# Reordering the query and key projections of the forgetting-attention pairs, with their PSUM banks and the waits of the first score block

A Trainium2 kernel in raw Bass, reviewed for correctness before it was run.

## The reference

~~~python
import jax
import jax.numpy as jnp
from jax import lax
import numpy as np
D_MODEL = 1024
BATCH = 1
SEQ = 1024
DEPTH = 1
CHUNK = 64
Q_BLOCK = 128
FOX_HEAD_DIM = 64
FOX_WIDTH = D_MODEL // 2
FOX_HEADS = FOX_WIDTH // FOX_HEAD_DIM
MLSTM_HEAD_DIM = 128
MLSTM_WIDTH = D_MODEL - FOX_WIDTH
MLSTM_HEADS = MLSTM_WIDTH // MLSTM_HEAD_DIM
MIX_WIDTH = FOX_WIDTH + MLSTM_WIDTH
CONV_WIDTH = 4
D_FF = 2816
N_MOD = 9
EPS = 1e-6
IN_SIZES = (FOX_WIDTH, FOX_WIDTH, FOX_WIDTH, FOX_HEADS,
            MLSTM_WIDTH, MLSTM_WIDTH, MLSTM_WIDTH, MLSTM_WIDTH, MLSTM_HEADS, MLSTM_HEADS)
IN_COLS = sum(IN_SIZES)
kernel_name = 'hymba_fox_mlstm_macaron_adaln'
def _split_points(sizes):
    pts, acc = [], 0
    for s in sizes[:-1]:
        acc += s
        pts.append(acc)
    return pts
def rms_normalize(x):
    xf = x.astype(jnp.float32)
    y = xf * lax.rsqrt(jnp.mean(xf * xf, axis=-1, keepdims=True) + EPS)
    return y.astype(x.dtype)
def modulate(h, shift, scale):
    return h * (1 + scale[:, None, :]) + shift[:, None, :]
def swiglu(h, w_in, w_out):
    g, u = jnp.split(h @ w_in, 2, axis=-1)
    return (jax.nn.silu(g) * u) @ w_out
def to_heads(t, n_heads):
    b, s, _ = t.shape
    return t.reshape(b, s, n_heads, -1).transpose(0, 2, 1, 3)
def from_heads(t):
    b, h, s, d = t.shape
    return t.transpose(0, 2, 1, 3).reshape(b, s, h * d)
def causal_depthwise_conv(x, w, b):
    ch = x.shape[-1]
    y = lax.conv_general_dilated(
        x, w[:, None, :], window_strides=(1,), padding=[(CONV_WIDTH - 1, 0)],
        dimension_numbers=('NWC', 'WIO', 'NWC'), feature_group_count=ch)
    return y + b
def forgetting_attention(q, k, v, log_f):
    b, h, s, dh = q.shape
    nb = s // Q_BLOCK
    cum = jnp.cumsum(log_f, axis=-1)
    kpos = jnp.arange(s)
    qb = q.reshape(b, h, nb, Q_BLOCK, dh).transpose(2, 0, 1, 3, 4)
    cb = cum.reshape(b, h, nb, Q_BLOCK).transpose(2, 0, 1, 3)
    qpos = kpos.reshape(nb, Q_BLOCK)
    scale = dh ** -0.5
    def block(args):
        q_i, c_i, pos_i = args
        logits = jnp.einsum('bhqd,bhkd->bhqk', q_i, k).astype(jnp.float32) * scale
        logits = logits + c_i[..., :, None] - cum[..., None, :]
        logits = jnp.where(pos_i[:, None] >= kpos[None, :], logits, -jnp.inf)
        p = jax.nn.softmax(logits, axis=-1)
        return jnp.einsum('bhqk,bhkd->bhqd', p.astype(v.dtype), v)
    out = lax.map(block, (qb, cb, qpos))
    return out.transpose(1, 2, 0, 3, 4).reshape(b, h, s, dh)
def mlstm_chunkwise(q, k, v, i_pre, log_f):
    b, h, s, dh = q.shape
    nc = s // CHUNK
    f32 = jnp.float32
    qc = q.astype(f32).reshape(b, h, nc, CHUNK, dh)
    kc = (k.astype(f32) * dh ** -0.5).reshape(b, h, nc, CHUNK, dh)
    vc = v.astype(f32).reshape(b, h, nc, CHUNK, dh)
    ic = i_pre.reshape(b, h, nc, CHUNK)
    a = jnp.cumsum(log_f.reshape(b, h, nc, CHUNK), axis=-1)
    g = a[..., -1]
    w_end = g[..., None] - a + ic
    def step(carry, xs):
        c_mat, n_vec, m = carry
        k_j, v_j, w_j, g_j = xs
        m_new = jnp.maximum(g_j + m, jnp.max(w_j, axis=-1))
        decay = jnp.exp(g_j + m - m_new)
        wt = jnp.exp(w_j - m_new[..., None])
        c_new = decay[..., None, None] * c_mat + jnp.einsum('bhl,bhld,bhle->bhde', wt, v_j, k_j)
        n_new = decay[..., None] * n_vec + jnp.einsum('bhl,bhle->bhe', wt, k_j)
        return (c_new, n_new, m_new), (c_mat, n_vec, m)
    init = (jnp.zeros((b, h, dh, dh), f32), jnp.zeros((b, h, dh), f32), jnp.zeros((b, h), f32))
    xs = (kc.transpose(2, 0, 1, 3, 4), vc.transpose(2, 0, 1, 3, 4),
          w_end.transpose(2, 0, 1, 3), g.transpose(2, 0, 1))
    _, (c_st, n_st, m_st) = lax.scan(step, init, xs)
    c_st = c_st.transpose(1, 2, 0, 3, 4)
    n_st = n_st.transpose(1, 2, 0, 3)
    m_st = m_st.transpose(1, 2, 0)
    causal = jnp.tril(jnp.ones((CHUNK, CHUNK), dtype=bool))
    d_log = a[..., :, None] - a[..., None, :] + ic[..., None, :]
    d_log = jnp.where(causal, d_log, -jnp.inf)
    inter = a + m_st[..., None]
    m_t = jnp.maximum(inter, jnp.max(d_log, axis=-1))
    p = jnp.exp(d_log - m_t[..., None])
    inter_w = jnp.exp(inter - m_t)
    scores = jnp.einsum('bhntd,bhnsd->bhnts', qc, kc) * p
    num = (jnp.einsum('bhnts,bhnsd->bhntd', scores, vc)
           + inter_w[..., None] * jnp.einsum('bhnde,bhnte->bhntd', c_st, qc))
    den = scores.sum(-1) + inter_w * jnp.einsum('bhne,bhnte->bhnt', n_st, qc)
    out = num / jnp.maximum(jnp.abs(den), jnp.exp(-m_t))[..., None]
    return out.reshape(b, h, s, dh)
def hybrid_mixer(h, w_in, b_fox_f, b_m_i, b_m_f, w_conv, b_conv, g_mhn, w_out):
    b, s, _ = h.shape
    f32 = jnp.float32
    proj = h @ w_in
    fq, fk, fv, ff, mq, mk, mv, mo, mi, mf = jnp.split(proj, _split_points(IN_SIZES), axis=-1)
    log_f_a = jax.nn.log_sigmoid((ff + b_fox_f).astype(f32)).transpose(0, 2, 1)
    y_a = from_heads(forgetting_attention(to_heads(fq, FOX_HEADS), to_heads(fk, FOX_HEADS),
                                          to_heads(fv, FOX_HEADS), log_f_a))
    qk = jax.nn.silu(causal_depthwise_conv(jnp.concatenate([mq, mk], axis=-1), w_conv, b_conv))
    mq_c, mk_c = jnp.split(qk, 2, axis=-1)
    i_pre = (mi + b_m_i).astype(f32).transpose(0, 2, 1)
    log_f_b = jax.nn.log_sigmoid((mf + b_m_f).astype(f32)).transpose(0, 2, 1)
    h_b = mlstm_chunkwise(to_heads(mq_c, MLSTM_HEADS), to_heads(mk_c, MLSTM_HEADS),
                          to_heads(mv, MLSTM_HEADS), i_pre, log_f_b)
    h_b = rms_normalize(h_b.transpose(0, 2, 1, 3)) * g_mhn.reshape(MLSTM_HEADS, MLSTM_HEAD_DIM).astype(f32)
    y_b = jax.nn.sigmoid(mo) * h_b.reshape(b, s, MLSTM_WIDTH).astype(h.dtype)
    return jnp.concatenate([y_a, y_b], axis=-1) @ w_out
def setup_inputs(seed: int = 0) -> dict:
    key = jax.random.key(seed)
    ks = jax.random.split(key, 20)
    f32 = jnp.float32
    def dense(k, shape, fan_in):
        return jax.random.normal(k, shape, f32) * fan_in ** -0.5
    def small(k, shape, s=0.02):
        return jax.random.normal(k, shape, f32) * s
    L = DEPTH
    return {
        'x': jax.random.normal(ks[0], (BATCH, SEQ, D_MODEL), f32),
        'c': jax.random.normal(ks[1], (BATCH, D_MODEL), f32),
        'w_ada': dense(ks[2], (L, D_MODEL, N_MOD * D_MODEL), D_MODEL),
        'b_ada': small(ks[3], (L, N_MOD * D_MODEL)),
        'w_ffn1_in': dense(ks[4], (L, D_MODEL, 2 * D_FF), D_MODEL),
        'w_ffn1_out': dense(ks[5], (L, D_FF, D_MODEL), D_FF),
        'w_mix_in': dense(ks[6], (L, D_MODEL, IN_COLS), D_MODEL),
        'b_fox_f': jnp.linspace(1.0, 5.0, FOX_HEADS, dtype=f32)[None] + small(ks[7], (L, FOX_HEADS), 0.1),
        'b_m_i': small(ks[8], (L, MLSTM_HEADS), 0.1),
        'b_m_f': jnp.linspace(3.0, 6.0, MLSTM_HEADS, dtype=f32)[None] + small(ks[9], (L, MLSTM_HEADS), 0.1),
        'w_conv': dense(ks[10], (L, CONV_WIDTH, 2 * MLSTM_WIDTH), CONV_WIDTH),
        'b_conv': small(ks[11], (L, 2 * MLSTM_WIDTH)),
        'g_mhn': 1.0 + small(ks[12], (L, MLSTM_WIDTH)),
        'w_mix_out': dense(ks[13], (L, MIX_WIDTH, D_MODEL), MIX_WIDTH),
        'w_ffn2_in': dense(ks[14], (L, D_MODEL, 2 * D_FF), D_MODEL),
        'w_ffn2_out': dense(ks[15], (L, D_FF, D_MODEL), D_FF),
        'g_final': 1.0 + small(ks[16], (D_MODEL,)),
    }
def reference(x, c, w_ada, b_ada, w_ffn1_in, w_ffn1_out, w_mix_in, b_fox_f, b_m_i, b_m_f,
              w_conv, b_conv, g_mhn, w_mix_out, w_ffn2_in, w_ffn2_out, g_final):
    c_act = jax.nn.silu(c)
    for layer in range(DEPTH):
        mod = c_act @ w_ada[layer] + b_ada[layer]
        (sh1, sc1, gt1, sh2, sc2, gt2, sh3, sc3, gt3) = jnp.split(mod, N_MOD, axis=-1)
        h = modulate(rms_normalize(x), sh1, sc1)
        x = x + 0.5 * gt1[:, None, :] * swiglu(h, w_ffn1_in[layer], w_ffn1_out[layer])
        h = modulate(rms_normalize(x), sh2, sc2)
        y = hybrid_mixer(h, w_mix_in[layer], b_fox_f[layer], b_m_i[layer], b_m_f[layer],
                         w_conv[layer], b_conv[layer], g_mhn[layer], w_mix_out[layer])
        x = x + gt2[:, None, :] * y
        h = modulate(rms_normalize(x), sh3, sc3)
        x = x + 0.5 * gt3[:, None, :] * swiglu(h, w_ffn2_in[layer], w_ffn2_out[layer])
    return rms_normalize(x) * g_final
_drawn_inputs = setup_inputs
def setup_inputs(seed=0):
    import zlib
    import numpy as np
    out = dict(_drawn_inputs(seed))
    spreads = {}
    factors = {'b_m_i': 64.0, 'b_conv': 8.0, 'g_mhn': 24.86, 'g_final': 2.836}
    for name, (base, spread) in spreads.items():
        noise = np.random.default_rng([zlib.crc32(name.encode()), seed]).standard_normal(out[name].shape)
        drawn = base * np.exp(spread * noise) if base else spread * noise
        out[name] = jnp.asarray(drawn.astype(out[name].dtype))
    for name, factor in factors.items():
        out[name] = (out[name] * factor).astype(out[name].dtype)
    return out
~~~

## The kernel before

This version passed the check below.

Parts that the change does not touch are left out, as marked.

~~~python
import math
from collections import namedtuple
from contextlib import ExitStack
import concourse.bass as bass
from concourse import mybir
F32 = mybir.dt.float32
F32R = mybir.dt.float32r
BF16 = mybir.dt.bfloat16
ALU = mybir.AluOpType
ACT = mybir.ActivationFunctionType
AX = mybir.AxisListType
P = 128
BANK = 512
EPS = 1e-6
NEG = -1e30
Part = namedtuple("Part", "sync gpsimd scalar vector tensor")
class Core:
    X, H_HI, H_LO = 0, 32, 64
    T2_LO, T1_HI, T2_HI, T4_HI = 0, 8, 16, 24
    W_RAW = (96, 140)
    RING_A, RING_B = 112, 156
    T1_LO, T4_LO = 124, 132
    G, U, ADA, SMALL, S_TEMP = 172, 180, 188, 199, 203.125
    ADA_RING, LEAD_ACC, START_JUNK, START_XN = 32, 140, 203.125, 188
    OPS, A_STAGE, W_STAGE = (140, 156), 96, 64
    T_LOW, T_HIGH = 192, 172
    TMP, XN_A, GATE, SHIFT = 122.25, 126.25, 130.25, 134.25
    SCALE1, XN_B, XN_T, JUNK = 188, 199.125, 172, 203.125
    def __init__(self, nc, ctx, x):
# ... lines 30 to 41 left out
        self.bank = ctx.enter_context(nc.psum_tensor("bank", [P, 8, BANK], F32))
        self.mod_rows = nc.dram_tensor("mod_rows", (9 * self.D,), F32, kind="Internal").ap()
    def sb(self, name, shape, dt=F32, ctx=None):
        return (ctx or self.ctx).enter_context(self.nc.sbuf_tensor(name, shape, dt))
    def at(self, name, shape, kb, dt=F32):
        return self.nc.alloc_sbuf_tensor_at(name, shape, dt, offset=self.origin + int(kb * 1024))
    def kept_sem(self, name):
        return self.spent.pop() if self.spent else self.nc.alloc_semaphore(name=name)
# ... lines 50 to 59 left out
class Norm:
# ... lines 61 to 166 left out
    def halve_act(self, act, t, hv):
        for half in range(2):
            turned, to = self._turned(t, half), hv.tile(t, half)
# ... lines 170 to 177 left out
    def halve_dve(self, dve, t, hv, stored):
        for half in range(2):
# ... lines 180 to 184 left out
            if t >= 4:
# ... lines 186 to 189 left out
                else:
# ... lines 191 to 194 left out
                    b12 = hv.tile(t, 0)
# ... lines 196 to 209 left out
class HalvedInput:
    OF = {"p1": "b11", "p2": "b21", "p3": "b22", "p6": "t2", "p7": "t3", "p5": "t1", "p4": "t4"}
    OPS = tuple(OF.values())
# ... lines 213 to 302 left out
class InWeights:
    N, R = 14, 7
    FIRST = ("p1", "p2", "p3", "p6", "p7", "p5", "p4")
    LATER = ("p1", "p2", "p6", "p7", "p5", "p3", "p4")
    SECOND = ("p1", "p5", "p2", "p6", "p7", "p3", "p4")
    SUM = {"p5": 1, "p7": 3, "p6": 5, "p3": 7}
# ... lines 309 to 405 left out
class FfnBuffers:
    def __init__(self, core, w_ada):
        c, KD, D = core, core.KD, core.D
        M = w_ada.shape[2] // D
# ... lines 410 to 453 left out
class Start:
    BY_PE, BY_DVE = ((0,), (7,)), ((1, 2, 3, 4, 5, 6, 7), (0, 1, 2, 3, 4, 5, 6))
    COLS_BANK = ((2, 3), (6, 7))
    FIRST, STEPS = 2, 8
    COLS, G = 896, 32
    TILES = COLS // G
    ROWS = (P, STEPS * TILES - P)
    CHANGED = ((0, 0, ALU.mult, 0.5), (0, 64, ALU.add, 1.0), (1, 32, ALU.add, 1.0), (1, 64, ALU.mult, 0.5))
    def __init__(self, core, x, c_vec, w_ada, b_ada, buf, halved):
        self.c, self.x, self.c_vec, self.w_ada, self.b_ada, self.hv = core, x, c_vec, w_ada, b_ada, halved
        D = core.D
# ... lines 465 to 501 left out
    def load(self, sp, first_weights):
        KD, D = self.c.KD, self.c.D
# ... lines 504 to 585 left out
    def keep_high(self, act, t):
        act.wait_ge(self.turned, 2 * t + 2)
        act.copy(self.hv.tile(t, 1), self._turned_src(t, 1)).then_inc(self.kept_high, 1)
    def keep_both(self, dve, t):
        self.keep_low(dve, t)
        dve.wait_ge(self.turned, 2 * t + 2)
        dve.tensor_copy(self.hv.tile(t, 1), self._turned_src(t, 1)).then_inc(self.kept_high, 1)
    def keep_low(self, dve, t):
        dve.wait_ge(self.turned, 2 * t + 1)
        dve.tensor_copy(self.hv.tile(t, 0), self._turned_src(t, 0)).then_inc(self.kept_low, 1)
# ... lines 596 to 633 left out
    def pe_columns(self, pe, half, columns, vector, first, ks=range(4)):
        KD = self.c.KD
# ... lines 636 to 676 left out
    def dve_cols(self, dve, half, part):
        KD = self.c.KD
# ... lines 679 to 882 left out
class FfnOut:
    ORDER = ("p1", "p5", "p6", "p3", "p7", "p2", "p4")
    X = ("p1", "p6", "p7", "p4")
    FRESH = ("p1", "p5", "p2")
    A = ("a11", "s1", "s2", "s4", "s3", "a12", "a22")
    W = {"p1": "w11", "p5": "w12", "p6": "w22", "p3": "w22", "p7": "w11", "p2": "w21", "p4": "w21"}
    SUMS = ("p5", "p6", "p7", "p4")
    TARGET = {"p1": (0, 0), "p5": (1, 1), "p6": (0, 1), "p3": (0, 1), "p7": (1, 1), "p2": (0, 0), "p4": (1, 0)}
    J, STAGES, RING = 11, 12, 4
    EARLY = 8
    BY_TILE = 3
    EVICT_AT = ((3, 5, 7, 9), (2, 3, 4, 5))
    X_AT = (5, 7, 9, 11, 13, 15, 17, 19)
# ... lines 896 to 1029 left out
def ffn(core, tag, buf, halved, weights, w_out, spill, x_dram, gate_row, next_mod=None, g_final=None, out=None,
        start_in=None, after=None, lead=None):
    nc, KD, D, NS = core.nc, core.KD, core.D, core.NS
    N, STEPS, FIRST = weights.N, weights.steps, weights.skip
    fo_operands = FfnOut.A
    LAST = STEPS - 1
# ... lines 1036 to 1060 left out
    BANK_OF = {"p1": 0, "p2": 0, "p6": 2, "p7": 2, "p5": 4, "p3": 4, "p4": 2}
# ... lines 1062 to 1575 left out
class MixerStart:
    EARLY = 4
    GATES_BANK = (7, 2)
    def __init__(self, core, w_mix_in, b_fox_f, b_m_i, b_m_f, w_conv, b_conv, g_mhn):
        KD = core.KD
        FH, MH, TAPS = b_fox_f.shape[1], b_m_i.shape[1], w_conv.shape[1]
        NG = FH + 2 * MH
# ... lines 1583 to 1618 left out
    def load(self, sp):
        FH, MH, NG, TAPS, FW, w_in = self.FH, self.MH, self.NG, self.TAPS, self.FW, self.w_in
        COL_F = 3 * FW
        COL_MG = COL_F + FH + 4 * (self.core.D - FW)
# ... lines 1623 to 1686 left out
def mixer(core, ms, w_mix_in, b_fox_f, b_m_i, b_m_f, w_conv, b_conv, g_mhn, w_mix_out,
          gate_row, x_spill):
    nc, KD, D, S, NS = core.nc, core.KD, core.D, core.S, core.NS
    FH, MH = b_fox_f.shape[1], b_m_i.shape[1]
    FW = D // 2
    HD = FW // FH
    MW = D - FW
    PAIRS = FH // 2
    TAPS = w_conv.shape[1]
    COL_Q, COL_K, COL_V, COL_F = 0, FW, 2 * FW, 3 * FW
    COL_MQ = COL_F + FH
    COL_MK, COL_MV, COL_MO, COL_MG = COL_MQ + MW, COL_MQ + 2 * MW, COL_MQ + 3 * MW, COL_MQ + 4 * MW
    NG = FH + 2 * MH
    NR = FH + MH
    V1 = P + 1
    K_SCALE = float(P) ** -0.5
    w_in = w_mix_in.rearrange("a (k p) n -> (a p) k n", p=P)
    w_out = w_mix_out.rearrange("a (k p) n -> (a p) k n", p=P)
    gate_rows = nc.dram_tensor("gate_rows", (NR * S,), F32, kind="Internal").ap()
# ... lines 1706 to 1711 left out
    NCONST = (TAPS + 1) * 2 * MH + MH
# ... lines 1713 to 1725 left out
    sums_ready, rows_ready = s("sums_ready"), s("rows_ready")
    rows_turned, rows_kept, rows_stored = s("rows_turned"), s("rows_kept"), s("rows_stored")
    const_turned, const_kept = s("const_turned"), s("const_kept")
    dve_step, act_step, pool_step = s("dve_step"), s("act_step"), s("pool_step")
    v_ready, v_kept_even, v_kept_odd = s("v_ready"), s("v_kept_even"), s("v_kept_odd")
    fq_ready, fq_kept, fq_cut = s("fq_ready"), s("fq_kept"), s("fq_cut")
    cum_loaded, cum_masked = s("cum_loaded"), s("cum_masked")
    score_ready, logit_done, prob_done = s("score_ready"), s("logit_done"), s("prob_done")
# ... lines 1734 to 1762 left out
    RP = 3
# ... lines 1764 to 1772 left out
    rows_in = esb("rows_in", [P, NR, NS])
    rows_out = esb("rows_out", [NR * NS, P])
    upper = esb("upper", [P, P])
    ones = esb("ones", [P, P])
    early.close()
    zrows = prob[:, 0, :]
    probT = fsb("probT", [P, 4 * S - 2 * P])
    low = fsb("low", [P, 4 * NS])
    rowsum = fsb("rowsum", [P, 2 * NS])
    rinv = core.at("mx_rinv", [P, 4, P], 120)
    wait_tile = fsb("wait_tile", [P, 2 * NS])
    fox.close()
    late = ExitStack()
    yT_ml = core.sb("mx_yT_ml", [P, MH, S], ctx=late)
    mo = core.sb("mx_mo", [P, S], ctx=late)
    ml = ExitStack()
    msb = lambda n, *a: core.sb(f"mx_{n}", *a, ctx=ml)
    v_ml = msb("v_ml", [P, NS, MH, V1])
    pre_q = msb("pre_q", [P, TAPS - 1 + S])
    pre_k = msb("pre_k", [P, TAPS - 1 + S])
    sg = msb("sg", [P, S])
    mqT = msb("mqT", [P, S])
    mkT = msb("mkT", [P, NS * V1])
    kw = msb("kw", [P, NS * V1])
    dec = msb("dec", [P, S])
    arg = msb("arg", [P, 4, NS])
    mst = msb("mst", [P, NS + 1])
    tiny = msb("tiny", [P, 8, NS])
    sq_junk = msb("sq_junk", [P, P])
    ml.close()
    late.close()
    gate = mo
    gate_0 = core.at("mx_gate_0", [P, BANK], 204.5)
    yf_hi, yf_lo = core.at("mx_yf_hi", [P, PAIRS, BANK], 0, F32R), core.at("mx_yf_lo", [P, PAIRS, BANK], 8, F32R)
    wo_hi, wo_lo = core.at("mx_wo_hi", [P, 2, 2 * BANK], 16, F32R), core.at("mx_wo_lo", [P, 2, 2 * BANK], 24, F32R)
    wo_raw = core.at("mx_wo_raw", [P, 2, 2 * BANK], 24)
    states = mkT[:, :].rearrange("p (c v) -> p c v", v=V1)
    o_all = kw[:, :].rearrange("p (c v) -> p c v", v=V1)
    kw_c = kw[:, 0:S]
    C_V = (0, 0)
    C_F = (2, 2)
    C_MV = (2 + PAIRS, 2 + PAIRS)
    C_M = (4 + PAIRS, 4 + PAIRS)
    C_O = (C_M[0] + 3 * MH // 2, C_M[1] + 3 * MH // 2)
    X_PER = 6
    OUT_LATE = (7, 4)
    max_turned_bank = core.bank[:, 6, 2 * P:2 * P + NR * NS]
    def w_cut_lo(pool, slot, c, hi=None, lo=None):
        hi, lo = (w_hi[:, slot, :], w_lo[:, slot, :]) if hi is None else (hi, lo)
        pool.wait_ge(w_hi_done[slot], c + 1)
        pool.tensor_tensor(lo, raw_w[:, slot, :], hi.bitcast(F32), ALU.subtract).then_inc(w_lo_done[slot], 1)
    def cut_y_lo(eng, k, done):
        eng.tensor_tensor(core.h_lo[:, k, BANK:S], yT_fox[:, k, BANK:S], core.h_hi[:, k, BANK:S].bitcast(F32),
                          ALU.subtract).then_inc(done, 1)
    def three(pe, dst, a_hi, a_lo, b_hi, b_lo, start, stop, skip=False):
        pe.matmul(dst, a_hi, b_hi, start=start, stop=False, skip_group_check=skip)
        pe.matmul(dst, a_hi, b_lo, start=False, stop=False, skip_group_check=skip)
        return pe.matmul(dst, a_lo, b_hi, start=False, stop=stop, skip_group_check=skip)
    def head_w(m):
        return m % 2, C_M[m % 2] + m // 2
    def token_product(pe, k, t, bank=None):
        slot, cols = k // 2 % 2, slice(k % 2 * BANK, (k % 2 + 1) * BANK)
        tok = slice(t * P, (t + 1) * P)
        return three(pe, core.bank[:, t, :] if bank is None else bank, core.h_hi[:, k, tok], core.h_lo[:, k, tok],
                     w_hi[:, slot, cols], w_lo[:, slot, cols], k == 0, k == KD - 1, bank is not None)
    def by_token(pe, c, ready, before, done_already, bank_of, ks=range(KD)):
        for k in ks:
            slot = k // 2 % 2
            if k % 2 == 0:
                pe.wait_ge(w_lo_done[slot], c[slot] + k // 4 + 1)
            for t in range(NS):
                if done_already(k, t):
                    continue
                before(k, t)
                mm = token_product(pe, k, t, bank_of(t))
                if k == KD - 1:
                    mm.then_inc(ready, 1)
            if k % 2 and k < KD - 1:
                mm.then_inc(w_used[slot], 1)
    def by_feature(pe, dst, slot, half, ks=range(KD)):
        tok = slice(half * BANK, (half + 1) * BANK)
        for k in ks:
            cols = slice(k * P, (k + 1) * P)
            mm = three(pe, dst, w_hi[:, slot, cols], w_lo[:, slot, cols],
                       core.h_hi[:, k, tok], core.h_lo[:, k, tok], k == 0, k == KD - 1)
        return mm
    def repeat(eng, n, body):
        body(0, True, False)
        with eng.Fori(1, n - 1) as i:
            body(i, False, False)
        body(n - 1, False, True)
    PER = 2 * NS
    HEAD = [n % 2 for n in range(PER)]
    BLOCK = [NS - 1 - n // 2 for n in range(PER)]
    STEP_OF = {5: 1, 6: 3, 7: 2}
    QK_ORDER = (1, 3, 2, 0)
    SHORT = PER // 2
    def pt_of(n, lo, hi):
        at = n % 2 * S if n // 2 % 2 == 0 else 2 * S + n % 2 * (S - P)
        return probT[:, at + lo:at + hi]
    def qk_bank(p, g):
        return core.bank[:, (7, 1, 1, 3)[g], :]
    def turned_bank(n, part):
        return core.bank[:, 4 + part if (BLOCK[n] + 1) * P > BANK else 4 + n % 2, :]
    LONG = [sum((BLOCK[m] + 1) * P > BANK for m in range(n + 1)) for n in range(PER)]
    def sync(sp):
        sp.wait_ge(recycled, 1)
        for slot, col in ((0, COL_Q), (1, COL_K)):
            w_load(sp, slot, C_F[slot], w_in[:, :, col:col + P])
        sp.wait_ge(rows_kept, 2)
        sp.dma_start(gate_rows.rearrange("(r n) -> r n", n=P), rows_out[:, :]).then_inc(rows_stored, 16)
        sp.wait_ge(rows_stored, 16)
        def fox_loads(p, first, last):
            if not first:
                sp.wait_ge(logit_done, p * PER)
            sp.dma_start(cum_bc[:, :, :], gate_rows[bass.ds(p * (2 * S), 2 * S)]
                         .rearrange("(e s) -> e s", e=2).partition_broadcast(P)).then_inc(cum_loaded, 16)
            if not last:
                for slot, col in ((0, COL_Q), (1, COL_K)):
                    w_load(sp, slot, p + (C_F[slot] + 1), w_in[:, :, bass.ds(p * P + (col + P), P)])
            if first:
                for t in range(NS):
                    sp.dma_start(x_spill[t * P:(t + 1) * P, :], core.xres[:, t, :]).then_inc(x_spilled, 16)
        repeat(sp, PAIRS, fox_loads)
        for piece in range(4):
            w_load(sp, piece % 2, C_MV[0] + piece // 2, w_in[:, 2 * piece:2 * piece + 2, COL_MV:COL_MV + MW])
        def head_load(m):
            col = m // 3 * P + (COL_MK, COL_MQ, COL_MO)[m % 3]
            w_load(sp, *head_w(m), w_in[:, :, col:col + P])
        for m in range(3):
            head_load(m)
        for h in range(MH):
            if h < MH - 1:
                head_load(3 * h + 3)
            else:
                for n in range(2, 4):
                    w_load(sp, n % 2, C_O[n % 2], w_out[:, 2 * n:2 * n + 2, 0:BANK])
            if h == 0:
                sp.wait_ge(y_done, PAIRS * NS)
            else:
                sp.wait_ge(num_ready, h * 3)
            sp.dma_start(dec[:, :], gate_rows[(FH + h) * S:(FH + h + 1) * S].partition_broadcast(P))\
                .then_inc(b_loaded, 16)
            if h < MH - 1:
                head_load(3 * h + 4)
                head_load(3 * h + 5)
            if h == 0:
                sp.wait_ge(x_spilled, NS * 16)
                sp.dma_start(gate_0[:, :], core.mod(gate_row)[:, 0:BANK]).then_inc(gate_loaded, 16)
                sp.dma_start(wo_raw.rearrange("p a (k n) -> p (a k) n", n=BANK), w_out[:, 0:4, 0:BANK])\
                    .then_inc(wo_loaded, 16)
        sp.wait_ge(x_ready, MH * X_PER)
        sp.wait_ge(yf_done, PAIRS)
        for src, dst in ((yf_hi, core.h_hi), (yf_lo, core.h_lo)):
            sp.dma_start(dst[:, 0:PAIRS, 0:BANK].bitcast(F32), src[:, :, :].bitcast(F32)).then_inc(yf_moved, 16)
        sp.wait_ge(sig_done, MH)
        sp.dma_start(gate[:, :], core.mod(gate_row)).then_inc(gate_row_loaded, 16)
        sp.wait_ge(yf_moved, 32)
        sp.wait_ge(num_ready, MH * 3)
    def gpsimd(pool):
        link = Chain(pool, pool_step)
        link(pool.memset(ones[:, :], 1.0))
        link(pool.affine_select(out=upper[:, :], in_=ones[:, :], compare_op=ALU.is_ge, fill=0.0,
                                base=0, pattern=[[1, P]], channel_multiplier=-1))
        link(pool.memset(mask_m[:, :], 0.0))
        pool.affine_select(out=mask_m[:, :], in_=mask_m[:, :], compare_op=ALU.is_ge, fill=NEG,
                           base=0, pattern=[[-1, P]], channel_multiplier=1).then_inc(pool_set, 1)
        pool.wait_ge(pool_set, 1)
        w_cut_lo(pool, 0, C_F[0])
        w_cut_lo(pool, 1, C_F[1])
        ms.clear_last(pool)
        def mask_block(p, q):
            cols = cum_bc[:, :, BLOCK[2 * q] * P:(BLOCK[2 * q] + 1) * P]
            if q == 0:
                pool.wait_ge(cum_loaded, p * 16 + 16)
            else:
                pool.wait_ge(logit_done, p * PER + 2 * q)
            pool.tensor_tensor(cols, cols, mask_m[:, :].unsqueeze(1).to_broadcast([P, 2, P]), ALU.subtract)\
                .then_inc(cum_masked, 1)
        def fox_cut(p, first, last):
            for q in range(NS):
                mask_block(p, q)
                if q in (1, 2):
                    w_cut_lo(pool, 2 - q, p + (C_F[2 - q] + 1))
        repeat(pool, PAIRS, fox_cut)
        for piece in range(2, 4):
            w_cut_lo(pool, piece % 2, C_MV[0] + piece // 2)
        for m in range(3):
            w_cut_lo(pool, *head_w(m))
        def gate_wo(piece):
            w = wo_raw[:, piece, :].rearrange("p (k n) -> p k n", k=2)
            pool.tensor_tensor(w, w, gate_0[:, :].unsqueeze(1).to_broadcast([P, 2, BANK]), ALU.mult)\
                .then_inc(wo_gated, 1)
        def cut_wo(piece):
            pool.wait_ge(wo_hi_done, piece + 1)
            pool.tensor_tensor(wo_lo[:, piece, :], wo_raw[:, piece, :], wo_hi[:, piece, :].bitcast(F32),
# ... lines 1969 to 2006 left out
    def scalar(act):
# ... lines 2008 to 2024 left out
        def keep_qk(p, g):
            half = slice((g % 2) * BANK, (g % 2 + 1) * BANK)
            act.wait_ge(fq_ready, p * 4 + (QK_ORDER.index(g) + 1))
            if g < 2:
                act.mul(fq_hi[:, half], qk_bank(p, g), -float(HD) ** -0.5).then_inc(fq_kept, 1)
            else:
                act.copy(fk_hi[:, half], qk_bank(p, g)).then_inc(fq_kept, 1)
        for g in QK_ORDER[0:3]:
            keep_qk(0, g)
        def exp_rows(p, n):
# ... lines 2035 to 2050 left out
        def fox_body(p, first, last):
            for q in range(1, NS + 1):
                if not last and q < NS and q - 1 in STEP_OF:
                    keep_qk(p + 1, STEP_OF[q - 1])
                exp_rows(p, 2 * q - 1)
                if q == 1:
# ... lines 2057 to 2064 left out
                else:
                    keep_pt(p, 2 * q - 1, first)
                    if not last:
                        keep_qk(p + 1, STEP_OF[q - 1])
                if q > 1:
                    keep_rinv(p, q - 2, first)
# ... lines 2071 to 2169 left out
    def vector(dve):
# ... lines 2171 to 2205 left out
        def cut_qk(p, g):
            half = slice((g % 2) * BANK, (g % 2 + 1) * BANK)
            hi, lo = ((fq_hi, fq_lo), (fk_hi, fk_lo))[g // 2]
            dve.wait_ge(fq_kept, p * 4 + (QK_ORDER.index(g) + 1))
            dve.scalar_tensor_tensor(lo[:, half], qk_bank(p, g), (-float(HD) ** -0.5, 1.0)[g // 2],
                                     hi[:, half].bitcast(F32), ALU.mult, ALU.subtract).then_inc(fq_cut, 1)
        cut_qk(0, QK_ORDER[0])
        dve.wait_ge(rows_turned, 1)
        dve.tensor_copy(rows_out[:, :], core.bank[0:NR * NS, 6, 0:P]).then_inc(rows_kept, 1)
        dve.wait_ge(rows_kept, 1)
        mlstm_rows = rows_out[FH * NS:, :]
        dve.tensor_tensor_scan(mlstm_rows, mlstm_rows, mlstm_rows, NEG, ALU.max, ALU.max).then_inc(rows_kept, 1)
        for g in QK_ORDER[1:3]:
            cut_qk(0, g)
        def logits(p, n, first):
# ... lines 2221 to 2252 left out
        def fox_body(p, first, last):
            link.at(p)
            for q in range(1, NS + 1):
                if not last and q < NS and q - 1 in STEP_OF:
                    cut_qk(p + 1, STEP_OF[q - 1])
                if q < NS:
                    logits(p, 2 * q, first)
# ... lines 2260 to 2266 left out
                if q == NS and not last:
                    cut_qk(p + 1, STEP_OF[q - 1])
                if q > 1:
                    normalise(p, q - 2)
# ... lines 2271 to 2337 left out
            def gain_on_gate():
                dve.wait_ge(sig_done, h + 1)
                dve.tensor_scalar(sg[:, :], sg[:, :], consts[:, bass.ds(h + (TAPS + 1) * 2 * MH, 1)], None,
                                  ALU.mult).then_inc(sg_done, 1)
            if not last:
                gain_on_gate()
            dve.wait_ge(weights_done, h * 2 + 2)
            link(dve.tensor_scalar(arg[:, 1, :], arg[:, 1, :], K_SCALE, None, ALU.mult))
            for half in range(2):
                c4 = slice(4 * half, 4 * half + 4)
                dve.wait_ge(kt_ready, h * 2 + (half + 1))
                dve.tensor_tensor(chunks(kw_c)[:, c4, :], chunks(core.bank[:, 4 + half, :]),
                                  arg[:, 1, c4].unsqueeze(2).to_broadcast([P, 4, P]), ALU.mult)\
                    .then_inc(kw_done, 1)
            for half in range(2):
                part = dec[:, half * BANK:(half + 1) * BANK]
                dve.wait_ge(qk_ready, h * 2 + (half + 1))
                dve.scalar_tensor_tensor(part, core.bank[:, 6 + half, :], K_SCALE, part, ALU.mult, ALU.mult)\
                    .then_inc(sp_done, 1)
            dve.memset(states[:, 0, :], 0.0).then_inc(state_done, 1)
            for j in range(NS - 1):
                dve.wait_ge(u_ready, h * 3 + (j // 3 + 1))
                dve.wait_ge(state_done, h * NS + (j + 1))
                dve.scalar_tensor_tensor(states[:, j + 1, :], states[:, j, :], arg[:, 0, j:j + 1],
                                         core.bank[:, 4 + j // 3, (j % 3) * V1:(j % 3 + 1) * V1],
                                         ALU.mult, ALU.add).then_inc(state_done, 1)
            if last:
                gain_on_gate()
            if h == MH - 2:
                gate_out(ms, dve, gate_0, 2, C_O).then_inc(gated, 1)
            for r in range(3):
                j0, j1 = 3 * r, min(3 * r + 3, NS)
                dve.wait_ge(inter_kept, h * NS + j1)
                dve.tensor_tensor(o_all[:, j0:j1, :], o_all[:, j0:j1, :],
                                  core.bank[:, (5, 7, 5)[r], 0:(j1 - j0) * V1]
                                  .rearrange("p (c v) -> p c v", v=V1), ALU.add).then_inc(o_done, 1)
            den = o_all[:, :, P:V1].rearrange("p c v -> p (c v)")
            dve.wait_ge(o_done, h * 3 + 3)
            link(dve.scalar_tensor_tensor(tiny[:, 1, :], den, -1.0, den, ALU.mult, ALU.max))
            link(dve.tensor_tensor(tiny[:, 1, :], tiny[:, 1, :], arg[:, 3, :], ALU.max))
            link(dve.reciprocal(tiny[:, 2, :], tiny[:, 1, :]))
            if last:
                dve.wait_ge(num_ready, h * 3 + 3)
                sq, o_late = chunks(dec[:, 0:BANK]), o_all[:, NS // 2:, 0:P]
                link(dve.tensor_tensor(sq, o_late, o_late, ALU.mult))
                link(dve.tensor_reduce(tiny[:, 0, NS // 2:], sq, AX.X, ALU.add))
            if h == MH - 2:
                gate_out(ms, dve, gate_0, 3, C_O).then_inc(gated, 1)
            dve.wait_ge(sq_done, h + 1)
            link(dve.tensor_tensor(tiny[:, 3, :], tiny[:, 0, :], tiny[:, 2, :], ALU.mult))
            link(dve.tensor_tensor(tiny[:, 3, :], tiny[:, 3, :], tiny[:, 2, :], ALU.mult))
            dve.tensor_scalar(tiny[:, 4, :], tiny[:, 3, :], 1.0 / P, EPS, ALU.mult, ALU.add)\
                .then_inc(var_done, 1)
            dve.wait_ge(rpow_done, h + 1)
            link(dve.tensor_tensor(tiny[:, 6, :], tiny[:, 5, :], tiny[:, 2, :], ALU.mult))
            for half in range(2):
                c4 = slice(4 * half, 4 * half + 4)
                dve.tensor_tensor(o_all[:, c4, 0:P], o_all[:, c4, 0:P],
                                  tiny[:, 6, c4].unsqueeze(2).to_broadcast([P, 4, P]), ALU.mult)\
                    .then_inc(yb_done, 1)
            if last:
                for half in range(2):
                    cols = slice(half * BANK, (half + 1) * BANK)
                    dve.wait_ge(ml_hi, 1)
                    dve.tensor_tensor(core.h_lo[:, PAIRS, cols], yT_ml[:, 0, cols],
                                      core.h_hi[:, PAIRS, cols].bitcast(F32), ALU.subtract).then_inc(ml_lo, 1)
                    dve.wait_ge(ybt_ready, h * 2 + half + 1)
                    dve.tensor_tensor(yT_ml[:, h, cols], core.bank[:, 5, :], sg[:, cols], ALU.mult).then_inc(y_kept, 1)
        for h in range(MH):
            ml_body(h, h == 0, h == MH - 1)
    def tensor(pe):
        def early_values(t, ks):
            for k in ks:
                mm = token_product(pe, k, t, ms.values_bank(t))
            return mm
        pe.wait_ge(zrow_kept, 1)
        early_values(3, range(2))
        pe.wait_ge(small_loaded, 16 * 8)
        pe.transpose(core.bank[:, 3, BANK - P:BANK - P + NCONST], const_rows[:, :], core.ident[0:NCONST, 0:NCONST])\
            .then_inc(const_turned, 1)
        pe.wait_ge(zrow_kept, 2)
        for t in range(NS):
            mm = pe.transpose(core.bank[:, 3, t * 2 * NG:(t + 1) * 2 * NG], zrows[0:2 * NG, t * P:(t + 1) * P],
                              core.ident[0:2 * NG, 0:2 * NG])
        mm.then_inc(z_ready, 1)
        early_values(6, range(2))
        pe.wait_ge(z_done, 2)
        pe.wait_ge(const_kept, 1)
        early_values(7, range(2)).then_inc(w_used[0], 1)
        early_values(3, range(2, 4))
        early_values(6, range(2, 4))
        early_values(7, range(2, 4)).then_inc(w_used[1], 1)
        by_token(pe, C_V, v_ready, lambda k, t: None, lambda k, t: False, ms.values_bank, range(ms.EARLY, KD))
        def project_qk(p, g, ks=range(KD)):
            if g % 2:
                pe.wait_ge(w_lo_done[g // 2], p + (C_F[g // 2] + 1))
            if g == 2 and ks[0] == 0:
                pe.wait_ge(fq_cut, p * 4 + 1)
            mm = by_feature(pe, qk_bank(p, g), g // 2, g % 2, ks)
            if ks[-1] == KD - 1:
                mm.then_inc(fq_ready, 1)
        def project_q0(p, first, ks):
            if ks[0] == 0 and not first:
                pe.wait_ge(y_done, p * NS)
            mm = by_feature(pe, qk_bank(p, 0), 0, 0, ks)
            if ks[-1] == KD - 1:
                mm.then_inc(fq_ready, 1)
        pe.wait_ge(v_kept_odd, 3)
        project_qk(0, 1, range(2))
        pe.wait_ge(logf_done, 1)
        pe.wait_ge(pool_set, 1)
        pe.wait_ge(v_kept_even, NS // 2)
        pe.wait_ge(v_kept_odd, NS // 2)
        flat = lambda t: t[:, :, :].rearrange("p k n -> p (k n)")
        pe.matmul(core.bank[:, 4, 0:NS * NG], upper[:, :], flat(logf), start=True, stop=True)
        pe.matmul(core.bank[:, 5, 0:NS * NG], ones[:, :], flat(logf), start=True, stop=True)\
            .then_inc(sums_ready, 1)
        project_qk(0, 1, range(2, KD))
        project_qk(0, 3)
        pe.wait_ge(rows_ready, 1)
        pe.transpose(core.bank[0:NR * NS, 6, 0:P], rows_in[:, :, :].rearrange("p r t -> p (r t)"),
                     core.ident[:, :]).then_inc(rows_turned, 1)
        project_qk(0, 2)
        def scores(p, q, first):
            i = BLOCK[2 * q]
            w, rows = (i + 1) * P, slice(i * P, (i + 1) * P)
            heads = [slice(e * HD, (e + 1) * HD) for e in range(2)]
            if q == 0:
                pe.wait_ge(fq_cut, p * 4 + 3)
                if first:
                    pe.wait_ge(rows_kept, 2)
            if BLOCK[2 * q] == NS // 2 - 1:
                pe.wait_ge(fq_cut, p * 4 + 4)
            if not (first and q == 0):
                pe.wait_ge(logit_done, p * PER + 2 * q)
            for b in range((w + BANK - 1) // BANK):
                k0, k1 = b * BANK, min((b + 1) * BANK, w)
                k2 = max(k1, k0 + 2 * P)
                for m, (left, right) in enumerate(((fq_hi, fk_hi), (fq_hi, fk_lo), (fq_lo, fk_hi))):
                    for e in range(2):
                        mm = pe.matmul(core.bank[:, 2 * e + b, 0:k2 - k0], left[heads[e], rows],
                                       right[heads[e], k0:k2], start=(m == 0), stop=(m == 2))
                        if m == 2 and k1 == w:
                            mm.then_inc(score_ready, 1)
        def turn_prob(p, n, first):
            i = BLOCK[n]
            pe.wait_ge(prob_done, p * PER + (n + 1))
            if n >= 1:
                pe.wait_ge(pt_act, p * PER + (n if n <= SHORT else n - 1))
                if n <= SHORT + 1:
                    pe.wait_ge(pt_dve, p * LONG[-1] + LONG[n - 1])
            elif not first:
                pe.wait_ge(pt_act, p * PER)
            for j in range(i + 1):
                mm = pe.transpose(turned_bank(n, j // 4)[:, (j % 4) * P:(j % 4 + 1) * P],
                                  prob[:, n % RP, j * P:(j + 1) * P], core.ident[:, :])
            mm.then_inc(pt_ready, 1)
        def values(p, q, first):
            i, bank = BLOCK[2 * q], core.bank[:, 6 + q % 2, :]
            pe.wait_ge(pt_act, p * PER + (2 * q + 2))
            if LONG[2 * q + 1] > (LONG[2 * q - 1] if q else 0):
                pe.wait_ge(pt_dve, p * LONG[-1] + LONG[2 * q + 1])
            if not (first and q < 2):
                pe.wait_ge(y_done, p * NS + (q - 1))
            if q == 1:
                pe.wait_ge(fq_cut, p * 4 + 4)
            for j in range(i + 1):
                for e in range(2):
                    pe.matmul(bank[e * HD:(e + 1) * HD, 0:P], v_fox[:, j, bass.ds(p * (2 * HD) + e * HD, HD)],
                              pt_of(2 * q + e, j * P, (j + 1) * P), start=(j == 0), stop=(j == i))
        def turn_rinv(p, q):
            bank = core.bank[:, 6 + q % 2, :]
            pe.wait_ge(rinv_made, p * NS + (q + 1))
            pe.transpose(bank[:, P:2 * P], rinv[:, q % 2, :], core.ident[:, :]).then_inc(pv_ready, 1)
        def first_mv(t, ks):
            for k in ks:
                pe.wait_ge(w_lo_done[k // 2], C_MV[k // 2] + 1)
                token_product(pe, k, t, core.bank[:, t, :])
        def fox_body(p, first, last):
            project_q0(p, first, range(2 if first else 0, KD - 2))
            for q in range(1, NS):
                scores(p, q, first)
                if q in (6, 7):
                    values(p, q - 2, first)
                    turn_rinv(p, q - 2)
                    turn_prob(p, 2 * q - 2, first)
                else:
                    turn_prob(p, 2 * q - 2, first)
                    if q == 1:
                        project_q0(p, first, range(KD - 2, KD))
                    else:
                        values(p, q - 2, first)
                        turn_rinv(p, q - 2)
                turn_prob(p, 2 * q - 1, first)
                if q in STEP_OF and not last:
                    if STEP_OF[q] % 2:
                        pe.wait_ge(logit_done, p * PER + NS)
                    project_qk(p + 1, STEP_OF[q], range(KD) if q < NS - 1 else range(KD // 2))
                if last and q >= NS - 2:
                    first_mv(1, range(2) if q == NS - 2 else range(2, 4))
            turn_prob(p, PER - 2, first)
            if last:
                first_mv(3, range(2))
            turn_prob(p, PER - 1, first)
            if last:
                first_mv(3, range(2, 4))
            if not last:
                project_qk(p + 1, STEP_OF[NS - 1], range(KD // 2, KD))
            values(p, NS - 2, first)
            values(p, NS - 1, first)
            turn_rinv(p, NS - 2)
            turn_rinv(p, NS - 1)
            if not last:
                scores(p + 1, 0, False)
        project_q0(0, True, range(2))
        scores(0, 0, True)
        pe.transpose(max_turned_bank, rows_out[:, :], core.ident[0:NR * NS, 0:NR * NS]).then_inc(max_turned, 1)
        for p in range(PAIRS):
            fox_body(p, p == 0, p == PAIRS - 1)
        def mv_waits(k, t):
            if k == 0 and t in (0, 4):
                if t == 0:
                    pe.wait_ge(logit_done, PAIRS * PER)
                else:
                    pe.wait_ge(y_done, PAIRS * NS)
        by_token(pe, C_MV, v_ready, mv_waits, lambda k, t: k < 4 and t in (1, 3), lambda t: core.bank[:, t, :])
        def project(h, g, ks=range(KD)):
            slot, c = head_w(3 * h + g // 2)
            if g % 2 == 0:
                pe.wait_ge(w_lo_done[slot], c + 1)
            if g >= 4:
                pe.wait_ge(x_kept, h * X_PER + (g - 3))
# ... lines 2570 to 2574 left out
        AHEAD = 3
# ... lines 2576 to 2940 left out
def program(nc, x, c, w_ada, b_ada, w_ffn1_in, w_ffn1_out, w_mix_in, b_fox_f, b_m_i, b_m_f,
            w_conv, b_conv, g_mhn, w_mix_out, w_ffn2_in, w_ffn2_out, g_final, out):
    with ExitStack() as ctx:
# ... lines 2944 to 2946 left out
        hidden = nc.dram_tensor("hidden", (7 * w_ffn1_out.shape[1] // (2 * P), P, BANK), F32, kind="Internal").ap()
        x_spill = nc.dram_tensor("x_spill", (core.S, core.D), F32, kind="Internal").ap()
# ... lines 2949 to 2963 left out
_INS = ['x', 'c', 'w_ada', 'b_ada', 'w_ffn1_in', 'w_ffn1_out', 'w_mix_in', 'b_fox_f', 'b_m_i', 'b_m_f',
        'w_conv', 'b_conv', 'g_mhn', 'w_mix_out', 'w_ffn2_in', 'w_ffn2_out', 'g_final']
def kernel(**inputs):
# ... lines 2967 to 2971 left out
    for name in _INS:
        a = np.ascontiguousarray(inputs[name])
        arrays[f"in_{name}"] = a
        args.append(nc.dram_tensor(f"in_{name}", a.shape, mybir.dt.from_np(a.dtype), kind="ExternalInput").ap())
    shape = inputs['x'].shape
    args.append(nc.dram_tensor("out_y", shape, F32, kind="ExternalOutput").ap())
# ... lines 2978 to 2981 left out
~~~

## The change

Each head pair projects four pieces: two halves of queries (g = 0, 1) and two halves of keys (g = 2, 3). The change brings the first key half forward to second place and moves the second key half to third. Banks 1 and 3 are swapped between the two key halves to match. The first score block of a pair can then start on keys 0 to 511 once two pieces are cut, and waits for the third piece only before keys 512 to 1023, so TensorE idles less at the start of each pair.

~~~diff
--- before.py
+++ after.py
@@ -1863,16 +1863,16 @@
         body(n - 1, False, True)
     PER = 2 * NS
     HEAD = [n % 2 for n in range(PER)]
     BLOCK = [NS - 1 - n // 2 for n in range(PER)]
-    STEP_OF = {5: 1, 6: 3, 7: 2}
-    QK_ORDER = (1, 3, 2, 0)
+    STEP_OF = {5: 1, 6: 2, 7: 3}
+    QK_ORDER = (1, 2, 3, 0)
     SHORT = PER // 2
     def pt_of(n, lo, hi):
         at = n % 2 * S if n // 2 % 2 == 0 else 2 * S + n % 2 * (S - P)
         return probT[:, at + lo:at + hi]
     def qk_bank(p, g):
-        return core.bank[:, (7, 1, 1, 3)[g], :]
+        return core.bank[:, (7, 1, 3, 1)[g], :]
     def turned_bank(n, part):
         return core.bank[:, 4 + part if (BLOCK[n] + 1) * P > BANK else 4 + n % 2, :]
     LONG = [sum((BLOCK[m] + 1) * P > BANK for m in range(n + 1)) for n in range(PER)]
     def sync(sp):
@@ -2428,11 +2428,11 @@
         early_values(6, range(2, 4))
         early_values(7, range(2, 4)).then_inc(w_used[1], 1)
         by_token(pe, C_V, v_ready, lambda k, t: None, lambda k, t: False, ms.values_bank, range(ms.EARLY, KD))
         def project_qk(p, g, ks=range(KD)):
-            if g % 2:
+            if g in (1, 2):
                 pe.wait_ge(w_lo_done[g // 2], p + (C_F[g // 2] + 1))
-            if g == 2 and ks[0] == 0:
+            if g == 3 and ks[0] == 0:
                 pe.wait_ge(fq_cut, p * 4 + 1)
             mm = by_feature(pe, qk_bank(p, g), g // 2, g % 2, ks)
             if ks[-1] == KD - 1:
                 mm.then_inc(fq_ready, 1)
@@ -2452,27 +2452,27 @@
         pe.matmul(core.bank[:, 4, 0:NS * NG], upper[:, :], flat(logf), start=True, stop=True)
         pe.matmul(core.bank[:, 5, 0:NS * NG], ones[:, :], flat(logf), start=True, stop=True)\
             .then_inc(sums_ready, 1)
         project_qk(0, 1, range(2, KD))
-        project_qk(0, 3)
+        project_qk(0, 2)
         pe.wait_ge(rows_ready, 1)
         pe.transpose(core.bank[0:NR * NS, 6, 0:P], rows_in[:, :, :].rearrange("p r t -> p (r t)"),
                      core.ident[:, :]).then_inc(rows_turned, 1)
-        project_qk(0, 2)
+        project_qk(0, 3)
         def scores(p, q, first):
             i = BLOCK[2 * q]
             w, rows = (i + 1) * P, slice(i * P, (i + 1) * P)
             heads = [slice(e * HD, (e + 1) * HD) for e in range(2)]
-            if q == 0:
-                pe.wait_ge(fq_cut, p * 4 + 3)
-                if first:
-                    pe.wait_ge(rows_kept, 2)
+            if q == 0 and first:
+                pe.wait_ge(rows_kept, 2)
             if BLOCK[2 * q] == NS // 2 - 1:
                 pe.wait_ge(fq_cut, p * 4 + 4)
             if not (first and q == 0):
                 pe.wait_ge(logit_done, p * PER + 2 * q)
             for b in range((w + BANK - 1) // BANK):
                 k0, k1 = b * BANK, min((b + 1) * BANK, w)
+                if q == 0:
+                    pe.wait_ge(fq_cut, p * 4 + (2 + b))
                 k2 = max(k1, k0 + 2 * P)
                 for m, (left, right) in enumerate(((fq_hi, fk_hi), (fq_hi, fk_lo), (fq_lo, fk_hi))):
                     for e in range(2):
                         mm = pe.matmul(core.bank[:, 2 * e + b, 0:k2 - k0], left[heads[e], rows],
~~~

## The check

The check is the build for the chip, then a run in the instruction-level simulator with its race detector on. The run must end, and the outputs must be finite and agree with the reference within bounds. The ways it can end:

A. it passes
B. a data race: two accesses to the same memory (SBUF, PSUM or DRAM) that nothing orders, a PSUM bank conflict among them
C. a semaphore race: a wait that different increments can meet, or an increment or clear that is not ordered with a wait and can change what the wait sees
D. deadlock or hang: instructions wait on each other for ever, whether the build finds the cycle, the simulator stops, or the run times out
E. NaN or inf turns up in an output or on the way
F. wrong values: finite, but they differ from the reference by more than the check allows
G. a read of memory that was never written or still holds another tile's data, or an access out of bounds
H. the build refuses the kernel: no space, an operand or instruction that the hardware rules do not allow, or a check of the builder such as low-precision accumulation
I. the chip stops the program with an error

## The review, before the run

**Semaphore counts.** `fq_ready`, `fq_kept` and `fq_cut` each rise four times per pair. PE, ACT and DVE all follow the one sequence 1, 2, 3, 0, through `QK_ORDER.index(g)` and `STEP_OF`. For `scores(p, 0)`, `fq_cut >= 4p+2` means g = 1 and g = 2 are cut, which is what b = 0 reads (query rows 896 to 1023, keys 0 to 511). `4p+3` adds g = 3 for b = 1. `score_ready` still fires only where `k1 == w`. Safe.

**Weights.** g = 1 is the first user of slot 0 and g = 2 is now the first user of slot 1. `if g in (1, 2)` waits for both `w_lo_done` counts. Slot 1 is still finished after the third piece and slot 0 after the fourth. Safe.

**PSUM banks.**
- g = 1 and g = 3 share bank 1. g = 3 waits for `fq_cut >= 4p+1`, so g = 1 has been read.
- g = 2 takes bank 3. At step 6 its value is even, so the `logit_done` wait is skipped, but step 5 (g = 1) already waited for `p * PER + NS`. Blocks q >= 4 use only banks 0 and 2.
- Score half b = 0 writes banks 0 and 2, which hold no projection. Half b = 1 writes banks 1 and 3 after the third cut.
- At the start of pair 0, `v_kept_odd` and `v_kept_even` at `NS // 2` free the value banks before g = 2 enters bank 3.

Safe.

**Deadlock.** The step 6 projection is followed by an ACT keep and a DVE cut at q = 7, in the same slots that g = 3 held before. No cycle appears.

**SBUF operands: the place that deserves the least trust.** `fq_hi`, `fq_lo`, `fk_hi` and `fk_lo` are indexed by token only. Pair p+1 overwrites pair p in place, so each half needs its last reader to be done.
- Query half 1 (g = 1) is last read by `scores(p, 3)`. Projecting it at step 5 is safe.
- Key half 1 (g = 3) is read only where w > 512, so also last by `scores(p, 3)`. It could go at step 6 or 7.
- Key half 0 (g = 2) is read by every block. `scores(p, 7)` has i = 0, w = 128, `k2 = max(128, 256) = 256`, so it reads `fk_hi[:, 0:256]` and `fk_lo[:, 0:256]`.

The PE order near the end of pair p is now: `scores(p, 6)`, the step 6 transposes and values, `project_qk(p+1, 2)`, then `scores(p, 7)`. The last projection matmul raises `fq_ready` to 4(p+1)+2.

ACT at q = 7 runs `keep_qk(p + 1, STEP_OF[6])` with g = 2. It waits only for that count and then runs `act.copy(fk_hi[:, half], ...)` over columns 0 to 511. Its earlier work in program order concerns rows before block 7, so nothing makes it wait for the six matmuls of `scores(p, 7)`.

DVE has the same hole. At q = 7, `cut_qk(p + 1, 2)` writes `fk_lo[:, 0:512]` before `logits(p, 14)`, and that call is the first on DVE to need block 7's scores. In the other direction, `scores(p, 7)` waits for `logit_done >= 16p+14`, which concerns rows 0 to 13 and says nothing of the keep.

A PE read and an ACT write of `fk_hi[:, 0:256]` are therefore unordered, and so are a PE read and a DVE write of `fk_lo`. The first case is p = 0, and it recurs for each pair but the last. The Trainium skill's architecture overview says engines run in parallel and are ordered only by semaphores, so PE's own program order does not hold ACT back.

The old order hid this need. g = 2 was at step 7, projected after `scores(p, 7)` on PE, so its `fq_ready` count also proved that the last key read was done. At step 6 stood g = 3, whose half no remaining block reads. If the copy wins, token block 0 of pair p is scored with pair p+1's keys, giving finite wrong values. The race detector should report the overlap first.

**Numerics, shapes, dtypes.** The products and their operands are unchanged.

Chances: A 3%, B 89%, C 1%, D 2%, E 0.5%, F 3%, G 1%, H 0.3%, I 0.2%.
Forecast: B.

## The result

The version failed with a data race.

~~~text
RaceCondition: Single-core race (core 0)
WRITE(mx_fk_hi) without proper synchronization with prior op READ(mx_fk_hi) which is PE instruction #3542, but this WRITE is only synchronized with PE instructions through #3537.
Prior Instruction I-14613 :  PE Matmult out=[dt.float32@bank_set:[[4096, 128], [1, 256]]] in=[dt.float32r@mx_fk_hi_set:[[1024, 64], [1, 256]], dt.float32r@mx_fq_lo_set:[[1024, 64], [1, 128]]] start_tensor_calc=False stop_tensor_calc=True tile_size=(64, 128) tile_position=(0, 0)  update:S[ada_loaded6]++1
Current Instruction I-4473 : ACT TensorCopy wait:S[c_act_done]>=6 out=[dt.float32r@mx_fk_hi_set:[[1024, 128], [1, 512]]] in=[dt.float32@bank_set+1536:[[4096, 128], [1, 512]]]  update:S[b_kept]++1
~~~

## The repair

A later version passed the same check. Against the failing version:

~~~diff
--- before.py
+++ after.py
@@ -2022,18 +2022,20 @@
             act.wait_ge(v_ready, t + 1)
             act.copy(v_fox[:, t, :], ms.values_bank(t)).then_inc(v_kept_even, 1)
         w_cut_hi(act, 1, C_F[1], freed=(v_ready, NS))
         def keep_qk(p, g):
             half = slice((g % 2) * BANK, (g % 2 + 1) * BANK)
             act.wait_ge(fq_ready, p * 4 + (QK_ORDER.index(g) + 1))
             if g < 2:
                 act.mul(fq_hi[:, half], qk_bank(p, g), -float(HD) ** -0.5).then_inc(fq_kept, 1)
             else:
+                if g == 2 and not (isinstance(p, int) and p == 0):
+                    act.wait_ge(score_ready, p * PER)
                 act.copy(fk_hi[:, half], qk_bank(p, g)).then_inc(fq_kept, 1)
         for g in QK_ORDER[0:3]:
             keep_qk(0, g)
         def exp_rows(p, n):
             w = (BLOCK[n] + 1) * P
             act.wait_ge(logit_done, p * PER + (n + 1))
             rows = prob[:, n % RP, 0:w]
             act.activation(rows, rows, ACT.Exp, bias=low[:, n:n + 1], scale=-1.0,
                            accum_out=rowsum[:, n:n + 1]).then_inc(prob_done, 1)
~~~

## Why

**The fault.** The change sets `STEP_OF = {5: 1, 6: 2, 7: 3}`, so the first key half (g = 2) of pair p+1 is projected at step 6 of pair p. On PE that is before `scores(p, 7)`. The operands `fk_hi` and `fk_lo` hold one pair only and are overwritten in place.

`scores(p, 7)` works on token block 0. There w = 128, and `k2 = max(k1, k0 + 2 * P)` gives 256, so it still reads columns 0 to 255 of pair p's keys.

On ACT, `keep_qk(p + 1, 2)` waits only for `fq_ready` and then writes columns 0 to 511 with `act.copy(fk_hi[:, half], qk_bank(p, g))`. The last projection matmul of g = 2 raises that count. It proves that PE got as far as that matmul, and says nothing of the six score matmuls issued after it.

**The message, item by item.**
- The ACT wait is for 6. With `QK_ORDER.index(2)` = 1, `p * 4 + (QK_ORDER.index(g) + 1)` is 6 for p = 1, so this is pair 1's copy during pair 0. The printed semaphore names fit `kept_sem`, which hands out spent semaphores under old names; that `c_act_done` stands for `fq_ready` is inferred from the count.
- The ACT source starts at `bank_set+1536`, three banks of 512, which is the new bank of g = 2. The destination is 512 columns from 0.
- The PE read is 256 columns of `mx_fk_hi` against `mx_fq_lo` with no printed offset. That means query rows 0 to 127 and block 0, and so q = 7.
- The synchronised point is #3537. If that is the last projection matmul, the score matmuls are #3538 to #3543 in the order m, then e. #3542 is m = 2, e = 0, the product of `fq_lo` and `fk_hi` at `tile_position=(0, 0)`, as printed.

In the previous order g = 2 stood at step 7, behind `scores(p, 7)` on PE. Its `fq_ready` count then also showed that the last key read was over. Step 6 held g = 3, whose columns 512 and up have their last reader in `scores(p, 3)`.

**The repair.** It adds one condition and one wait: `act.wait_ge(score_ready, p * PER)` before the g = 2 copy. `scores` raises `score_ready` once per head in each block, which is 2 × 8 = 16 = `PER` a pair. A value of 16p therefore needs both final matmuls of `scores(p-1, 7)`. The count cannot have run past 16p by then, because `scores(p, 0)` waits for `fq_cut >= 4p+2`, which itself needs this copy.

DVE needs no line of its own. `cut_qk` waits for `fq_kept`, which this same ACT copy raises, and the `fk_lo` products precede the last matmul in PE order.

The test on `isinstance(p, int)` only leaves the wait out for pair 0, which has no earlier readers. Nothing in the repair is unrelated to the race.

This is a cure: the wait is for increments carried by the last two of the reading matmuls, behind the others in PE order. A new wait can close a cycle, but here `scores(p, 7)` waits for `logit_done >= 16p+14`, which DVE raises before it waits at `cut_qk`. The passing run shows no deadlock either.

**Not settled.** The tool printed one pair only. The `fk_lo` overlap and the later pairs follow from the code but are not shown. Whether wrong values would have been computed is not run.

## On a chip

The fault could do harm on a chip: the ACT copy may replace pair p's keys while TensorE still reads them for token block 0, giving finite wrong attention for the first 128 tokens. It rests on the code and on the Trainium skill's architecture overview, which says engines run in parallel and are ordered only by semaphores. Whether the timing would ever let the copy win is not run.

## The review in hindsight

The review was right. The step that decided it was to list the last reader of each half operand and set it against the new step of its projection: `scores(p, 7)` "reads `fk_hi[:, 0:256]`" while g = 2 is now projected before it. The next step asked what ACT waits for, and found only the `fq_ready` count of the projection. The message names that pair of accesses, in pair 0, as predicted.

One small gap remains. The review called the DVE write of `fk_lo` "the same hole" without adding that `cut_qk` waits on `fq_kept`, which the ACT copy raises. That line shows that one wait on ACT would close both.

## What to carry to other kernels

When work is moved earlier in one engine's order, list the buffers that its consumers overwrite and find the last reader of each old value. A wait on a producer's count says nothing of what that engine issues after that increment, so a read that now follows it on the same engine loses the protection that its old place gave. Check each piece of a split buffer separately: here the second key half could stand at step 6, and the first could not without a wait for the last score block.
